# A change to a kernel

A Trainium2 kernel in Tile. Each change is traced through the code before it is run; then its result is given, and at the end why.

## The inputs

From the reference program:

~~~python
D_MODEL = 1024
BATCH = 1
SEQ = 512
DEPTH = 2
HEAD_DIM = 64
N_Q_HEADS = 8
N_KV_HEADS = 2
GQA_GROUP = N_Q_HEADS // N_KV_HEADS
WINDOW = 128
ROPE_THETA = 10000.0
RET_HEADS = 4
RET_QK_DIM = 128
RET_V_DIM = 2 * RET_QK_DIM
RET_CHUNK = 128
RET_THETA = 10000.0
D_FF = 4 * D_MODEL
EPS = 1e-6
ATT_Q = N_Q_HEADS * HEAD_DIM
ATT_KV = N_KV_HEADS * HEAD_DIM
RET_QK = RET_HEADS * RET_QK_DIM
RET_V = RET_HEADS * RET_V_DIM
SPLIT_SIZES = (ATT_Q, ATT_KV, ATT_KV, RET_QK, RET_QK, RET_V, RET_V, D_MODEL, D_MODEL)
W_IN = sum(SPLIT_SIZES)
SPLIT_POINTS = tuple(int(v) for v in np.cumsum(SPLIT_SIZES)[:-1])
GRID_W = 64
CTX_LEN = 256
D_MIX = D_MODEL
D_MLSTM = D_MIX // 2
D_NA = D_MIX - D_MLSTM
H_MLSTM = D_MLSTM // HEAD_DIM
H_NA = D_NA // HEAD_DIM
N_GATE = 4 * H_MLSTM
D_IN = 4 * D_MLSTM + 3 * D_NA + N_GATE
MLSTM_CHUNK = 64
NA_ROWS_MAX = 8
NA_COLS = 16
D_FF_2 = 4 * D_MODEL
N_MOD = 6
ROPE_BASE = 10000.0
F_BIAS_LO = 3.0
F_BIAS_HI = 6.0
_drawn_inputs = setup_inputs
def setup_inputs(seed=0):
    out = dict(first_inputs(seed))
    for name, value in second_inputs(seed + 1).items():
        if name != "x":
            out[name + "_2"] = value
    return out
def setup_inputs(seed=0):
    import zlib
    import numpy as np
    out = dict(_drawn_inputs(seed))
    spreads = {}
    factors = {'sinks': 6.938,
     'norm1_g_2': 5.777,
     'mlstm_norm_g_2': 8.0,
     'rpb_2': 8.0,
     'norm2_g_2': 4.381,
     'final_g_2': 2.844}
    for name, (base, spread) in spreads.items():
        noise = np.random.default_rng([zlib.crc32(name.encode()), seed]).standard_normal(out[name].shape)
        drawn = base * np.exp(spread * noise) if base else spread * noise
        out[name] = jnp.asarray(drawn.astype(out[name].dtype))
    for name, factor in factors.items():
        out[name] = (out[name] * factor).astype(out[name].dtype)
    return out
~~~

## The kernel

This version passes the check below. Parts that the changes do not touch are left out, as marked.

~~~python
import itertools
import numpy as np
import concourse.bass as bass
from concourse import mybir
F32 = mybir.dt.float32
F32R = mybir.dt.float32r
AF = mybir.ActivationFunctionType
ALU = mybir.AluOpType
AX = mybir.AxisListType
PSUM = bass.MemoryType.PSUM
NEG = -1.0e30
EPS = 1e-6
T = 512
D = 1024
KT = 8
NU = 53
FF = 4096
Z_IN = 6912
def host_constants():
    c = {}
    c["c_id"] = np.eye(128, dtype=np.float32)
    pos = np.arange(T, dtype=np.float64)
    p = np.arange(128)
    inv = 10000.0 ** (-(p % 32) / 32.0)
    ang = inv[:, None] * pos[None]
    sgn = np.where((p % 64) < 32, -1.0, 1.0)
    rope = np.stack([np.cos(ang), np.sin(ang) * sgn[:, None]], 1)
# ... lines 28 to 30 left out
    ret = np.stack([np.cos(ang), np.sin(ang) * sgn[:, None]], 1)
    c["c_rot"] = np.concatenate([rope, ret], 1).astype(np.float32)
# ... lines 33 to 46 left out
    c["c_axial"] = np.stack([np.cos(ang), np.sin(ang) * sgn[:, None]], 1).astype(np.float32)
# ... lines 48 to 55 left out
    for pr in range(4):
# ... lines 57 to 63 left out
    def patch(c0, w):
        return np.tile(np.arange(c0, c0 + w), 8)[None]
# ... lines 66 to 75 left out
def woven(main, nmain, side, nside):
    j = 0
    for i, _ in enumerate(main):
        while side is not None and j * nmain < (i + 1) * nside:
            j += 1
            if next(side, StopIteration) is StopIteration:
                side = None
        yield
    if side is not None:
        yield from side
def weave(main, nmain, side, nside):
    run(woven(main, nmain, side, nside))
def run(*gens):
# ... lines 89 to 94 stand in the diff
            if 0 <= i - d < n:
                stages[d](i - d)
        yield
def chain(*gens):
    for g in gens:
        yield from g
class Net:
    def __init__(self, tc, A, out):
        self.tc = tc
        self.nc = tc.nc
        self.A = A
# ... lines 106 to 108 left out
    def mark(self, label):
        if self.marks is not None:
            self.marks.append((self.nc.next_id(), label))
    def nm(self, base):
        self.n += 1
        return f"{base}_{self.n}"
    def pool(self, name, bufs=1, space=None):
        if space is None:
            return self.tc.tile_pool(name=name, bufs=bufs)
        return self.tc.tile_pool(name=name, bufs=bufs, space=space)
    def t(self, pool, shape, dt=F32, tag=None, bufs=None):
        tag = tag or self.nm("t")
        kw = {} if bufs is None else {"bufs": bufs}
        return pool.tile(shape, dt, name=self.nm(tag), tag=tag, **kw)
    def u(self, n=T, dt=F32):
        return self.t(self.up, [128, T], dt, "u")[:, :n]
# ... lines 125 to 148 left out
        nc.scalar.activation(hi, src, AF.Copy, scale=g)
        nc.vector.scalar_tensor_tensor(lo, src, g, hi.bitcast(F32), op0=ALU.mult, op1=ALU.subtract)
        return hi, lo
    def w_load(self, ap, kt, cols):
        st = self.t(self.wp, [128, 2048], F32, "wst", 2)
# ... lines 154 to 165 left out
    def w_tiles(self, ap, kt):
        C = ap.shape[1]
        per = 2048 // (kt * 128)
        for c0 in range(0, C, per * 128):
# ... lines 170 to 178 left out
    def gemm_t(self, w, xs, n, kt, order=None):
        wh, wl = w
        ps = self.ps("g")[:, :n]
        order = list(order or range(kt))
        for k in order:
            self.mm3(ps, wh[:, k], wl[:, k], xs[k][0], xs[k][1], k == order[0], k == order[-1])
        return ps
    def products(self, ap, xs, n, kt, sink, order=None):
        for i, w in enumerate(self.w_tiles(ap, kt)):
            sink(i, self.gemm_t(w, xs, n, kt, order))
            yield
    def tok_products(self, ap, xs, nb, evac):
        cols = ap.shape[1]
        kper = 1024 // cols
        ws = []
        for k0 in range(0, KT, kper):
            v = self.w_load(ap[k0 * 128 : (k0 + kper) * 128, :], kper, cols)
            ws.append(self.w_split(v, kper, cols))
        mm = self.nc.tensor.matmul
        for b in range(nb):
            ps = self.ps("g")[:, :cols]
            bs = slice(b * 128, (b + 1) * 128)
            for k in range(KT):
                wh, wl = ws[k // kper]
                kk = k % kper
                mm(out=ps, lhsT=xs[k][0][:, bs], rhs=wh[:, kk], start=k == 0, stop=False)
                mm(out=ps, lhsT=xs[k][0][:, bs], rhs=wl[:, kk], start=False, stop=False)
                mm(out=ps, lhsT=xs[k][1][:, bs], rhs=wh[:, kk], start=False, stop=k == KT - 1)
            evac(b, ps)
            yield
    def sq_acc(self, acc, src, first, n=T):
# ... lines 210 to 238 left out
    def rms_end(self, acc, square=False, n=T):
        nc = self.nc
        nb = n // 128
        ps = self.ps("t")
# ... lines 243 to 254 left out
    def transposes(self, srcs, n):
        for k in range(KT):
            ps = self.ps("g")
            for b in range(n // 128):
                self.nc.tensor.transpose(ps[:, b * 128 : (b + 1) * 128],
                                         srcs[b][k // 4][:, (k % 4) * 128 : (k % 4 + 1) * 128], self.ident)
            yield k, ps[:, :n]
    def load_tokens(self, ap, n):
        srcs = []
        for b in range(n // 128):
            srcs.append([self.u(), self.u()])
# ... lines 266 to 268 left out
    def get_x(self, d, n=T):
        src = self.packed(n)
        xs = []
        for k in range(KT):
            xs.append(next(src))
            self.nc.sync.dma_start(out=xs[k], in_=d[k])
        return xs
    def put_x(self, xs, d):
        for k in range(KT):
            self.nc.sync.dma_start(out=d[k], in_=xs[k])
    def swap_dma(self, dst, src, kind):
        dma = self.nc.sync.dma_start
        if kind == 0:
            for b in range(4):
                dma(out=dst[32 * b : 32 * b + 32], in_=src[32 * (b ^ 1) : 32 * (b ^ 1) + 32])
# ... lines 284 to 293 stand in the diff
        nc.vector.tensor_tensor(z, z, zs, op=ALU.add)
        return z
    def key_pairs(self, z, p0, n):
        nc = self.nc
        h2, l2 = self.pair(n)
        src = z[p0 : p0 + 64]
        nc.scalar.activation(h2[0:64], src, AF.Copy)
        nc.scalar.activation(h2[64:128], src, AF.Copy)
        same = h2[p0 : p0 + 64].bitcast(F32)
# ... lines 303 to 305 left out
    def query_stack(self, z, p0, n, perm=None):
        nc = self.nc
        qs = self.u(n, F32R)
        o = 64 - p0
        src = z[p0 : p0 + 64]
        a, b = qs[p0 : p0 + 64], qs[o : o + 64]
        if perm is not None:
            src, a, b = perm(src, False), perm(a, True), perm(b, True)
        nc.scalar.activation(a, src, AF.Copy)
        nc.vector.tensor_tensor(b, src, a.bitcast(F32), op=ALU.subtract)
        return qs
    def consts(self):
        nc, A = self.nc, self.A
        cp = self.cp
        self.ident = self.t(cp, [128, 128])
# ... lines 321 to 323 left out
    def attention(self, zq, zk, av, sink8, ao):
        nc = self.nc
        V = nc.vector
# ... lines 327 to 332 left out
        def scores(i):
# ... lines 334 to 344 left out
            S = self.ps("s").rearrange("p (j k) -> p j k", j=2)
            mx, den = pairs[p][:2]
            ss = self.u().rearrange("p (j k) -> p j k", j=2)
            nm = self.t(self.bp, [128, 2], F32, "nm", 3)
# ... lines 349 to 360 left out
        def turn(i):
            nb, k0, ss = units[i]
            pt = self.ps("t")
            for c in range(nb):
                for j in range(2):
                    nc.tensor.transpose(pt[:, (2 * c + j) * 128 : (2 * c + j + 1) * 128],
                                        ss[:, j, c * 128 : (c + 1) * 128], self.ident)
            P = self.u()
            if i % 2 == 0:
                nc.scalar.activation(P[:, : 256 * nb], pt[:, : 256 * nb], AF.Copy)
            else:
                V.tensor_copy(P[:, : 256 * nb], pt[:, : 256 * nb])
            units[i] = (nb, k0, P)
        def values(i):
# ... lines 375 to 384 left out
            if b == 3:
                mx, den, _ = pairs[p]
# ... lines 387 to 418 left out
        ps = self.ps("o")
# ... lines 420 to 435 left out
        nc.vector.tensor_tensor(z, ps, row, op=ALU.mult)
# ... lines 437 to 442 left out
        nc.vector.tensor_tensor(z, ps, row, op=ALU.mult)
        nc.scalar.activation(z, z, AF.Sigmoid)
        return z
    def mlp(self, w1, w2, xs, n, done, parts=4):
# ... lines 447 to 457 left out
    def first_block(self):
        nc, A = self.nc, self.A
        with self.pool("b1") as self.bp:
# ... lines 461 to 463 left out
            rows = self.u()
# ... lines 465 to 470 left out
            acc = self.u()
            xs, hs = [], []
# ... lines 473 to 485 left out
            for l in range(2):
                xs, acc, hs = self.hybrid(l, acc, hs, gm, sink8[:, 8 * l : 8 * l + 8])
        return xs, acc
    def final_norm(self, xs, acc, hx):
        _, row = self.rms_end(acc)
        yield
        acc = self.u()
        for k in range(KT):
            self.nc.vector.scalar_tensor_tensor(xs[k], xs[k], self.gm[:, 4, k : k + 1], row, op0=ALU.mult, op1=ALU.mult)
            self.sq_acc(acc, xs[k], k == 0)
            yield
        yield from self.modulate(xs, acc, self.mods[0], 0, 0, T, hx)
        self.put_x(xs, self.xd)
    def hybrid(self, l, acc, hs, gm, sink8):
        nc, A = self.nc, self.A
# ... lines 501 to 529 left out
        rt, gates, sg = [], [], []
# ... lines 531 to 545 left out
        for m in range(0, KT, 2):
# ... lines 547 to 549 left out
            cs = slice(128 * m, 128 * m + 256)
# ... lines 551 to 564 left out
        xs = self.get_x(self.xd)
        acc = self.u()
        hs = []
# ... lines 568 to 572 left out
        _, r2 = self.rms_end(acc, square=True)
        self.mark(f"mlp{l}")
        acc2 = self.u()
        nxt = []
# ... lines 577 to 601 left out
    def vec_cols(self):
        nc, A = self.nc, self.A
        self.vc = self.t(self.cp, [128, 2, 128])
        rows = self.u()
# ... lines 606 to 609 left out
        for i, nm in enumerate(("norm1_g_2", "norm2_g_2")):
# ... lines 611 to 614 left out
        ps = self.ps("t")
# ... lines 616 to 624 left out
        self.mods = [self.t(self.cp, [128, 48, 2]) for _ in range(2)]
    def modulation(self, l):
        nc, A = self.nc, self.A
# ... lines 628 to 630 left out
        for i in range(12):
# ... lines 632 to 645 left out
            nc.vector.tensor_reduce(red, pt.rearrange("p (m j c) -> p m c j", m=4, j=4)[:, :, 0:2, :], axis=AX.X, op=ALU.add)
            nc.vector.tensor_tensor(mod[:, 4 * i : 4 * i + 4], red,
                                    self.vc[:, 0, 48 * l + 4 * i : 48 * l + 4 * i + 4].unsqueeze(2).broadcast_to([128, 4, 2]),
                                    op=ALU.add)
            if i in (3, 9):
                w = 0 if i == 3 else 1
                sc = mod[:, 24 * w + 8 : 24 * w + 16, :]
                o = 96 + 16 * w + 8 * l
                nc.vector.scalar_tensor_tensor(sc, sc, 1.0, self.vc[:, 0, o : o + 8].unsqueeze(2).broadcast_to([128, 8, 2]),
                                               op0=ALU.add, op1=ALU.mult)
            yield
    def modulate(self, xs, acc, mod, which, c, n, hs):
        nc = self.nc
        _, row = self.rms_end(acc, n=n)
        sh = lambda k: mod[:, 24 * which + k, c : c + 1]
        sc = lambda k: mod[:, 24 * which + 8 + k, c : c + 1]
        if n != T:
            h = self.t(self.hp, [128, KT, 2, n], F32R, "hc", 1)
        yield
        for k in range(KT):
            t = self.u(n)
            nc.scalar.activation(t, xs[k], AF.Copy, scale=sc(k))
            (nc.gpsimd if k % 2 else nc.vector).tensor_tensor(t, t, row, op=ALU.mult)
            hi, lo = self.pair(n) if n == T else (h[:, k, 0], h[:, k, 1])
            nc.scalar.activation(hi, t, AF.Identity, bias=sh(k))
            nc.vector.scalar_tensor_tensor(lo, t, sh(k), hi.bitcast(F32), op0=ALU.add, op1=ALU.subtract)
            hs.append((hi, lo))
# ... lines 673 to 679 stand in the diff
        for i in range(4):
            nc.gpsimd.tensor_copy(st[:, :, 32 * i : 32 * i + 8], raw[:, :, 8 * i : 8 * i + 8])
        bias = self.t(self.bp, [128, 1], F32, "gb", 2)
        nc.gpsimd.memset(bias, 0.0)
        for i in range(4):
            nc.sync.dma_start(out=bias[32 * i : 32 * i + 8, :], in_=A["b_gate_2"][l, 8 * i : 8 * i + 8].unsqueeze(1),
                              allow_slow_non_contiguous=True)
        return self.w_split(st, KT, 128), bias
    def gate_rows(self, ps, bias, n, m0, res):
        nc = self.nc
        nch = n // 128
        V = nc.vector
        row = lambda: self.u(n)[0:64]
        ig = row()
        V.tensor_scalar(ig, ps[0:64], bias[0:64], None, op0=ALU.add)
        fz = row()
        V.tensor_scalar(fz, ps[64:128], bias[64:128], None, op0=ALU.add)
# ... lines 697 to 699 left out
        nc.scalar.activation(e, e, AF.Exp, scale=-1.0)
        s = row()
        V.tensor_scalar(s, e, 2.0, None, op0=ALU.add)
        V.reciprocal(s, s)
        V.tensor_tensor(s, s, e, op=ALU.mult)
        V.tensor_tensor(e, s, s, op=ALU.mult)
# ... lines 706 to 710 left out
        V.scalar_tensor_tensor(p, p, 1.0, s, op0=ALU.add, op1=ALU.mult)
        V.tensor_scalar(fz, fz, 0.0, None, op0=ALU.min)
# ... lines 713 to 722 left out
        V.tensor_tensor_scan(m[fw], fz[fw], ig[fw], i_fw, op0=ALU.add, op1=ALU.max)
        V.tensor_tensor_scan(m[bw, ::-1], fz[bw, ::-1], ig[bw, ::-1], i_bw, op0=ALU.add, op1=ALU.max)
        V.tensor_tensor_scan(b[fw], rst[fw], fz[fw], 0.0, op0=ALU.mult, op1=ALU.add)
# ... lines 726 to 728 left out
        V.tensor_tensor(a, b, m, op=ALU.subtract)
# ... lines 730 to 746 left out
        V.tensor_tensor(g(tmp), g(a), mb(0), op=ALU.add)
# ... lines 748 to 755 left out
        mend = self.t(self.bp, [64, 1], F32, "mend", 2)
        nc.gpsimd.memset(mend, 0.0)
        V.tensor_copy(mend[fw], m[fw, n - 1 : n])
        V.tensor_copy(mend[bw], m[bw, 0:1])
        dr = self.t(self.dp, [2, 64, T])
        nc.sync.dma_start(out=dr[0, :, :n], in_=a)
        nc.sync.dma_start(out=dr[1, :, :n], in_=e1[64:128])
        res += [dr, mend, e1, e2, we]
        yield
    def gate_cols(self, rows, n):
        nc = self.nc
        V = nc.vector
        nch = n // 128
        dr, mend, e1, e2, we = rows
        cols = self.t(self.bp, [128, 4, 4, 2, 8], F32, "gcols", 2)
        for c in range(nch):
            ps2 = self.ps("t")
            for i, e_ in enumerate((e1, e2)):
                nc.tensor.transpose(ps2[:, 128 * i : 128 * i + 128], e_[:, 128 * c : 128 * c + 128], self.ident)
            nc.scalar.activation(cols[:, c], ps2[:, :256].rearrange("p (q d h) -> p q d h", q=4, d=2)[:, :, :, 0:8], AF.Copy)
        psw = self.ps("t")
        sel = []
        for i in range(2):
            sel.append(self.u())
            nc.sync.dma_start(out=sel[i][0:64].rearrange("p (i c) -> p i c", i=4), in_=self.A["c_sel"][:, 4 * i : 4 * i + 4])
        for i in range(8):
            nc.tensor.matmul(out=psw[:, i * nch : (i + 1) * nch], lhsT=sel[i // 4][0:64, 128 * (i % 4) : 128 * (i % 4) + 128],
                             rhs=we[:, 0:nch], start=True, stop=True)
# ... lines 784 to 845 stand in the diff
            nc.sync.dma_start(out=W, in_=dr[0, r : r + 1, :n].broadcast_to([128, n]))
            nc.gpsimd.tensor_tensor(g(W), g(W), self.tri[:, d].unsqueeze(1).broadcast_to([128, nch, 128]), op=ALU.add)
# ... lines 848 to 853 stand in the diff
            if d == 0:
                S = Ss[i] = self.ps("s")
# ... lines 856 to 862 stand in the diff
            W = Ws.pop(i)
            o = self.ps("t")[:, : 65 * nch].rearrange("p (c e) -> p c e", e=65)
# ... lines 865 to 871 stand in the diff
            V.reciprocal(den, den)
            rb = den.unsqueeze(2).broadcast_to([128, nch, 64])
            if i % 4 == 0:
                Hs[p] = self.u(n)
            H = Hs[p].rearrange("p (c j e) -> p c j e", j=2, e=64)
            dst = H[:, :, j]
            if d == 0:
                V.tensor_tensor(dst, o[:, :, 0:64], rb, op=ALU.mult)
# ... lines 880 to 886 stand in the diff
            if i % 4 != 3:
                return
            ps = self.ps("t")
# ... lines 890 to 896 stand in the diff
        nch = n // 128
        nh = 2 * nch
        hv = H.rearrange("p (h e) -> p h e", e=64)
        wide = lambda ap: ap.unsqueeze(2).broadcast_to([128, nh, 64])
        mu, var, rs = [self.t(self.bp, [128, 8], F32, tag, 2)[:, :nh] for tag in ("mu", "var", "hrs")]
        V.tensor_reduce(mu, hv, axis=AX.X, op=ALU.add)
        V.tensor_scalar(mu, mu, -1.0 / 64, None, op0=ALU.mult)
        V.tensor_tensor(hv, hv, wide(mu), op=ALU.add)
        sq = self.u(n)
        nc.scalar.activation(sq, H, AF.Square)
        V.tensor_reduce(var, sq.rearrange("p (h e) -> p h e", e=64), axis=AX.X, op=ALU.add)
        for c in range(nch):
            cs = slice(128 * c, 128 * c + 128)
            nc.gpsimd.tensor_tensor(H[:, cs], H[:, cs], so[c][:, 128 * p : 128 * p + 128], op=ALU.mult)
        self.rstd_cols(rs, var, 64)
        V.tensor_tensor(hv, hv, wide(rs), op=ALU.mult)
    def out_gate(self, w, hs, n, l, so):
        nc = self.nc
        mg = self.u()
# ... lines 916 to 926 stand in the diff
            res.append(next(src))
            self.nc.scalar.activation(res[-1], ps, AF.Copy, scale=scale)
        return self.products(w, hs, n, KT, sink)
# ... lines 930 to 936 stand in the diff
                w[:, c0 : c0 + 256], hs, nch,
                lambda b, ps: nc.scalar.activation(va[:, b, c0 // 64 : c0 // 64 + 4, 0:64],
                                                   ps.rearrange("p (h e) -> p h e", e=64), AF.Copy))
    def na_pair(self, tag="o"):
        return self.ps(tag).rearrange("p (b j e) -> p b j e", j=2, e=64)
    def na_norm(self, po, den, nb):
        V = self.nc.vector
        V.reciprocal(den[:, 0:nb], den[:, 0:nb])
        ot = self.u(128 * nb)
        V.tensor_tensor(ot.rearrange("p (b e) -> p b e", e=64), po[:, 0:nb].rearrange("p b j e -> p (b j) e"),
                        den[:, 0:nb].rearrange("p b j -> p (b j)").unsqueeze(2).broadcast_to([128, 2 * nb, 64]), op=ALU.mult)
        return ot
    def na_finish(self, ot, nb, perm, ys):
# ... lines 950 to 952 left out
        for b in range(nb):
            nc.tensor.transpose(pt[:, 128 * b : 128 * b + 128], ot[:, 128 * b : 128 * b + 128], self.ident)
        hi, lo = self.pair(n)
        src = pt[:, :n]
        a, b_, s = (hi, lo, src) if perm is None else (perm(hi, False), perm(lo, False), perm(src, True))
        nc.scalar.activation(a, s, AF.Copy)
        nc.vector.tensor_tensor(b_, s, a.bitcast(F32), op=ALU.subtract)
        ys.append((hi, lo))
    def na_ctx(self, zq, zk, vc, ys):
# ... lines 962 to 966 left out
        def scores(i):
# ... lines 968 to 975 left out
            S = self.ps("s")[:, 0:256]
# ... lines 977 to 984 left out
        def turn(i):
            P = units[i]
            pt = self.ps("t")
            for c in range(2):
                nc.tensor.transpose(pt[:, 128 * c : 128 * c + 128], P[:, 128 * c : 128 * c + 128], self.ident)
            PT = units[i] = self.u(256)
            nc.vector.tensor_copy(PT, pt[:, 0:256])
# ... lines 992 to 1007 left out
    def bias_table(self, l, h):
        nc = self.nc
        raw = self.t(self.bp, [128, 8, 32], F32, "braw", 2)
# ... lines 1011 to 1018 left out
        for c0, w in ((16, 16), (8, 8), (8, 8), (0, 16), (16, 16), (0, 16), (8, 8), (16, 8)):
# ... lines 1020 to 1023 left out
    def na_x(self, l, zq, zk, V, zkc, vc, ys):
# ... lines 1025 to 1039 left out
        def prep(h):
            p, p0 = h // 2, 64 * (h % 2)
            heads[h] = (self.key_pairs(zk[p], p0, T), self.key_pairs(zkc[p], p0, 256),
                        self.query_stack(zq[p], p0, T, perm), self.bias_table(l, h))
        def scores(i):
# ... lines 1045 to 1053 left out
            S = self.ps("s")
# ... lines 1055 to 1064 left out
            nc.vector.tensor_tensor_reduce(S[:, 256:512], S[:, 256:512], tb[:, o : o + 256], 1.0, mx[:, 0:1],
                                           ALU.add, ALU.max, mx[:, 1:2])
            nc.vector.tensor_scalar(mx[:, 1:2], mx[:, 1:2], -1.0, None, op0=ALU.mult)
            P = units[i] = self.u()
            nc.scalar.activation(P, S, AF.Exp, bias=mx[:, 1:2], accum_out=pairs[h // 2][0][:, b, h % 2 : h % 2 + 1])
        def turn(i):
            P = units[i]
            pt = self.ps("t")
            for c in range(4):
                nc.tensor.transpose(pt[:, 128 * c : 128 * c + 128], P[:, 128 * c : 128 * c + 128], self.ident)
            PT = units[i] = self.u()
            nc.scalar.activation(PT[:, 0:224], pt[:, 0:224], AF.Copy)
            nc.vector.tensor_copy(PT[:, 224:512], pt[:, 224:512])
        def values(i):
# ... lines 1079 to 1081 left out
            if i % 8 == 0:
                pairs[p].append(self.na_pair())
            den, po = pairs[p]
            out = po[:, b, h % 2]
            hs = slice(64 * h, 64 * h + 64)
            _, v0, v1 = blocks[b]
            for c, v in enumerate((vc[0], vc[1], V[v0], V[v1])):
                mm(out=out, lhsT=PT[:, 128 * c : 128 * c + 128], rhs=v[:, hs], start=c == 0, stop=c == 3)
            if i % 8 == 7:
                pairs[p] = self.na_norm(po, den, 4)
        def finish(i):
# ... lines 1093 to 1099 stand in the diff
            z = self.u()
            g = ps.rearrange("p (r c) -> p r c", c=64)
            nc.scalar.activation(z[:, 0:384].rearrange("p (b r c) -> p r b c", b=3, r=8),
                                 g[:, :, 8:56].rearrange("p r (b c) -> p r b c", c=16), AF.Copy)
            nc.vector.tensor_copy(z[:, 384:448].rearrange("p (r c) -> p r c", r=8), g[:, :, 0:8])
# ... lines 1105 to 1164 stand in the diff
        def add(m, ps):
            V.scalar_tensor_tensor(xs[m], ps, mod[:, 16 + m, c : c + 1], xs[m], op0=ALU.mult, op1=ALU.add)
            self.sq_acc(acc, xs[m], m == 0, n)
        return acc, self.products(self.A["w_out_2"][l], ys, n, KT, add, [4, 5, 6, 7, 0, 1, 2, 3])
    def mlp2(self, l, xs, hs, mod, c, n, acc, parts):
        V = self.nc.vector
        def done(q, m, ps):
            V.scalar_tensor_tensor(xs[m], ps, mod[:, 40 + m, c : c + 1], xs[m], op0=ALU.mult, op1=ALU.add)
            if q == parts - 1:
                self.sq_acc(acc, xs[m], m == 0, n)
        return self.mlp(self.A["w_mlp1_2"][l], self.A["w_mlp2_2"][l], hs, n, done, parts)
    def ctx_start(self):
        nc = self.nc
        self.cacc = self.u(256)
        src = self.packed(256)
        xc = []
        for k, ps in self.transposes(self.load_tokens(self.A["ctx_2"][0], 256), 256):
            xc.append(next(src))
            nc.vector.tensor_copy(xc[k], ps)
            self.sq_acc(self.cacc, xc[k], k == 0, 256)
        yield
        self.put_x(xc, self.cd)
        self.hc = []
        yield from self.modulate(xc, self.cacc, self.mods[0], 0, 1, 256, self.hc)
    def second_block(self, xs, acc):
        C = 256
        with self.pool("b2") as self.bp:
            self.tri = self.const_load("c_tri", [128, 2, 128])
# ... lines 1193 to 1242 stand in the diff
            self.mark("xmlp1")
            xacc = self.u()
            run(self.mlp2(1, xs, hx, mods[1], 0, T, xacc, 4))
            self.mark("end")
            _, row = self.rms_end(xacc)
            for k in range(KT):
                self.nc.vector.scalar_tensor_tensor(xs[k], xs[k], self.vc[:, 1, 16 + k : 17 + k], row,
                                                    op0=ALU.mult, op1=ALU.mult)
            self.store_x(xs, self.out[0])
    def mix_in(self, l, ys):
        xs = self.get_x(self.xd)
        acc, g = self.mix_out(l, xs, ys, self.mods[l], 0, T)
        run(g)
        hx = []
        return xs, hx, self.modulate(xs, acc, self.mods[l], 1, 0, T, hx)
    def const_load(self, nm, sh):
        t = self.t(self.bp, sh)
        self.nc.sync.dma_start(out=t, in_=self.A[nm])
        return t
    def build(self):
        P = self.pool
        with P("cc") as self.cp, P("ww") as self.wp, P("hh") as self.hp, P("ss") as self.sp, P("uu", NU) as self.up, \
# ... lines 1265 to 1267 left out
            self.xd = [self.t(self.dp, [128, T]) for _ in range(KT)]
            self.cd = [self.t(self.dp, [128, 256]) for _ in range(KT)]
# ... lines 1270 to 1287 left out
~~~

## The check

Each version is built for the chip and then run in the instruction-level simulator with its race detector on. The run must end, and the outputs must be finite and agree with the reference within bounds. A version can fail by a data race, a semaphore race, a deadlock, NaN or inf, wrong values, a read of memory that it has not written, or a refusal by the build. The simulator fills memory that was never written with NaN and refuses most reads of bytes that still belong to an earlier tile. Tile gives a tile its slot at its first write; tiles of one tag take their slots in the order in which the code first writes them, while other ready work may be reordered; a deadlock over slots is found when the kernel is built. The race detector takes semaphore waits and drains, with what follows from them, as order. Queue order serves between TensorE's matmuls and transposes, except in the row-tile case below; on another engine it does not order a compute instruction's write after an earlier compute instruction's read, whatever the distance. It also counts as data races, when nothing orders them, two engines on one PSUM bank and 32-partition quadrant, reads included; two matmuls from different row tiles of one tiling mode into one bank and quadrant; and two Pool instructions in which different Q7 cores both read or both write the same 16 partitions, the cores being counted from each operand's start partition. A wait on an engine's compute instruction covers its earlier compute instructions. Most reads of SBUF or PSUM bytes last written under another tensor's name are refused, padding included.

## Change 1, to the kernel above

~~~diff
--- before.py
+++ after.py
@@ -89,6 +89,10 @@
     for g in gens:
         for _ in g:
             pass
+def mesh(*parts):
+    order = sorted(((i + 0.5) / n, k) for k, (_, n) in enumerate(parts) for i in range(n))
+    for _, k in order:
+        next(parts[k][0], None)
 def staged(n, *stages):
     for i in range(n + len(stages) - 1):
         for d in reversed(range(len(stages))):
@@ -284,10 +288,10 @@
         else:
             dma(out=dst[0:128:2], in_=src[1:128:2])
             dma(out=dst[1:128:2], in_=src[0:128:2])
-    def rotate(self, ps, cos, sin, kind):
+    def rotate(self, ps, cos, sin, kind, scale=1.0):
         nc = self.nc
         z, zs = self.u(), self.u()
-        nc.scalar.activation(z, ps, AF.Copy)
+        nc.scalar.activation(z, ps, AF.Copy, scale=scale)
         self.swap_dma(zs, z, kind)
         nc.vector.tensor_tensor(z, z, cos, op=ALU.mult)
         nc.gpsimd.tensor_tensor(zs, zs, sin, op=ALU.mult)
@@ -673,7 +677,7 @@
             yield
     def gate_weights(self, w_in, l):
         nc, A = self.nc, self.A
-        raw = self.t(self.bp, [128, KT, 32], F32, "gw", 1)
+        raw = self.u(256).rearrange("p (k c) -> p k c", k=KT)
         nc.sync.dma_start(out=raw, in_=w_in[:, 3584:3616].rearrange("(k p) c -> p k c", p=128))
         st = self.t(self.wp, [128, 2048], F32, "wst", 2)[:, :1024].rearrange("p (k c) -> p k c", k=KT)
         nc.gpsimd.memset(st, 0.0)
@@ -784,62 +788,60 @@
         wc = self.t(self.bp, [128, 8, 4], F32, "wc", 2)
         V.tensor_copy(wc[:, :, 0:nch], psw[:, 0 : 8 * nch].rearrange("p (i c) -> p i c", c=nch))
         return dr, cols, wc, mend
-    def mlstm_states(self, km, vaug, gates, C, n, st):
+    def states(self, s, n, C, st):
         nc = self.nc
         V = nc.vector
-        dr, cols, wc, mend = gates
+        km, va = s["km"], s["va"]
+        _, cols, wc, _ = s["gates"]
         nch = n // 128
-        kt = []
-        for c in range(nch):
+        new = st["C"] = self.t(self.bp, [128, 4, 2, 65], F32, "C", 2)
+        kt, vw, St = {}, {}, {}
+        def turn(p):
             ps = self.ps("t")
-            for i in range(4):
-                nc.tensor.transpose(ps[:, 128 * i : 128 * i + 128], km[i][:, 128 * c : 128 * c + 128], self.ident)
-            kt.append(self.u())
-            nc.scalar.activation(kt[c], ps, AF.Copy)
-        St = self.t(self.bp, [128, 4, 2, 4, 65], F32, "St", 1)
-        for d in range(2):
-            s0 = 0 if d == 0 else nch - 1
-            if C is None:
-                nc.gpsimd.memset(St[:, :, d, s0], 0.0)
-            else:
-                nc.gpsimd.tensor_copy(St[:, :, d, s0], C[:, :, d])
-        newC = self.t(self.bp, [128, 4, 2, 65], F32, "C", 2)
-        for step in range(nch):
+            for c in range(nch):
+                nc.tensor.transpose(ps[:, 128 * c : 128 * c + 128], km[p][:, 128 * c : 128 * c + 128], self.ident)
+            kt[p] = self.u(n)
+            nc.scalar.activation(kt[p], ps[:, :n], AF.Copy)
+            hs = slice(2 * p, 2 * p + 2)
+            vw[p] = [self.t(self.bp, [128, 4, 2, 65], F32, "vw", 3) for _ in range(2)]
             for d in range(2):
-                c = step if d == 0 else nch - 1 - step
-                vw = self.t(self.bp, [128, 8, 65], F32, "vw", 2)
-                nc.gpsimd.tensor_tensor(vw, vaug[:, c], cols[:, c, 2, d].unsqueeze(2).broadcast_to([128, 8, 65]), op=ALU.mult)
+                nc.gpsimd.tensor_tensor(vw[p][d][:, 0:nch], va[:, :, hs],
+                                        cols[:, 0:nch, 2, d, hs].unsqueeze(3).broadcast_to([128, nch, 2, 65]), op=ALU.mult)
+        def chain_(p):
+            S = St[p] = self.t(self.bp, [128, 2, 4, 65], F32, "St", 2)
+            for d in range(2):
+                s0 = 0 if d == 0 else nch - 1
+                if C is None:
+                    nc.gpsimd.memset(S[:, d, s0], 0.0)
+                else:
+                    nc.gpsimd.tensor_copy(S[:, d, s0], C[:, p, d])
                 ps = self.ps("t")
-                for h in range(8):
-                    p0 = 64 * (h % 2)
-                    nc.tensor.matmul(out=ps[p0 : p0 + 64, 65 * (h // 2) : 65 * (h // 2) + 65],
-                                     lhsT=kt[c][:, 64 * h : 64 * h + 64], rhs=vw[:, h], start=True, stop=True)
-                for p in range(4):
-                    nxt = c + 1 if d == 0 else c - 1
-                    dst = newC[:, p, d] if step == nch - 1 else St[:, p, d, nxt]
-                    V.scalar_tensor_tensor(dst, St[:, p, d, c], wc[:, 2 * p + d, c : c + 1], ps[:, 65 * p : 65 * p + 65],
+                for c in range(nch):
+                    for h in range(2):
+                        nc.tensor.matmul(out=ps[64 * h : 64 * h + 64, 65 * c : 65 * c + 65],
+                                         lhsT=kt[p][:, 128 * c + 64 * h : 128 * c + 64 * h + 64], rhs=vw[p][d][:, c, h],
+                                         start=True, stop=True)
+                order = list(range(nch)) if d == 0 else list(range(nch - 1, -1, -1))
+                for i, c in enumerate(order):
+                    dst = S[:, d, order[i + 1]] if i < nch - 1 else new[:, p, d]
+                    V.scalar_tensor_tensor(dst, S[:, d, c], wc[:, 2 * p + d, c : c + 1], ps[:, 65 * c : 65 * c + 65],
                                            op0=ALU.mult, op1=ALU.add)
-                yield
-        st["C"], st["m"], st["St"] = newC, mend, St
-    def mlstm_out(self, km, qm, vaug, gates, n, st, so, ys):
+        return turn, chain_, St
+    def mlstm_states(self, s, n, st):
+        turn, chain_, _ = self.states(s, n, None, st)
+        return staged(4, turn, chain_)
+    def mlstm(self, s, n, C, st, so, ys):
         nc = self.nc
         V = nc.vector
-        dr, cols, _, _ = gates
-        St = st["St"]
+        km, qm, vaug = s["km"], s["qm"], s["va"]
+        dr, cols, _, _ = s["gates"]
         nch = n // 128
         g = lambda ap: ap.rearrange("p (c t) -> p c t", t=128)
+        turn_k, chain_, St = self.states(s, n, C, st)
         qw, Ws, Ss, Hs = {}, {}, {}, {}
+        idle = lambda i: None
         def weights(i):
             p, j, d = i // 4, i // 2 % 2, i % 2
-            if i % 4 == 0:
-                qw[p] = []
-                for e in range(2):
-                    wb = self.u(n)
-                    for h in range(2):
-                        r = 32 * e + 2 * p + h
-                        nc.sync.dma_start(out=wb[64 * h : 64 * h + 64], in_=dr[1, r : r + 1, :n].broadcast_to([64, n]))
-                    V.scalar_tensor_tensor(wb, wb, 0.125, qm[p], op0=ALU.mult, op1=ALU.mult)
-                    qw[p].append(wb)
             h = 2 * p + j
             r = 32 * d + h
             W = Ws[i] = self.u(n)
@@ -848,6 +850,21 @@
             for c in range(nch):
                 cs = slice(128 * c, 128 * c + 128)
                 nc.scalar.activation(W[:, cs], W[:, cs], AF.Exp, bias=cols[:, c, 0, d, h : h + 1])
+            if i % 4 == 0:
+                turn_k(p)
+        def prepare(i):
+            if i % 4:
+                return
+            p = i // 4
+            qw[p] = []
+            for e in range(2):
+                wb = self.u(n)
+                for h in range(2):
+                    r = 32 * e + 2 * p + h
+                    nc.sync.dma_start(out=wb[64 * h : 64 * h + 64], in_=dr[1, r : r + 1, :n].broadcast_to([64, n]))
+                V.tensor_tensor(wb, wb, qm[p], op=ALU.mult)
+                qw[p].append(wb)
+            chain_(p)
         def scores(i):
             p, j, d = i // 4, i // 2 % 2, i % 2
             p0 = 64 * j
@@ -856,7 +873,7 @@
                 for c in range(nch):
                     cs = slice(128 * c, 128 * c + 128)
                     nc.tensor.matmul(out=S[:, cs], lhsT=km[p][p0 : p0 + 64, cs], rhs=qm[p][p0 : p0 + 64, cs], start=True, stop=True)
-            V.scalar_tensor_tensor(Ws[i], Ss[i - d][:, :n], 0.125, Ws[i], op0=ALU.mult, op1=ALU.mult)
+            V.tensor_tensor(Ws[i], Ws[i], Ss[i - d][:, :n], op=ALU.mult)
         def outs(i):
             p, j, d = i // 4, i // 2 % 2, i % 2
             h, p0 = 2 * p + j, 64 * j
@@ -865,7 +882,7 @@
             for c in range(nch):
                 cs = slice(128 * c, 128 * c + 128)
                 nc.tensor.matmul(out=o[:, c], lhsT=W[:, cs], rhs=vaug[:, c, h], start=True, stop=False)
-                nc.tensor.matmul(out=o[:, c], lhsT=qw[p][d][p0 : p0 + 64, cs], rhs=St[p0 : p0 + 64, p, d, c], start=False, stop=True)
+                nc.tensor.matmul(out=o[:, c], lhsT=qw[p][d][p0 : p0 + 64, cs], rhs=St[p][p0 : p0 + 64, d, c], start=False, stop=True)
             den = self.t(self.bp, [128, 4], F32, "mden", 3)[:, :nch]
             V.scalar_tensor_tensor(den, o[:, :, 64], -1.0, cols[:, 0:nch, 3, d, h], op0=ALU.mult, op1=ALU.max)
             V.tensor_tensor(den, den, o[:, :, 64], op=ALU.max)
@@ -880,7 +897,7 @@
             else:
                 tv = self.u(n)[:, : 64 * nch].rearrange("p (c e) -> p c e", e=64)
                 V.tensor_tensor(tv, o[:, :, 0:64], rb, op=ALU.mult)
-                V.tensor_tensor(dst, dst, tv, op=ALU.add)
+                nc.gpsimd.tensor_tensor(dst, dst, tv, op=ALU.add)
             if i % 4 == 3:
                 self.head_norm(Hs[p], p, so, n)
         def turn(i):
@@ -890,7 +907,7 @@
             for c in range(nch):
                 nc.tensor.transpose(ps[:, 128 * c : 128 * c + 128], Hs[i // 4][:, 128 * c : 128 * c + 128], self.ident)
             ys.append(self.split(ps[:, :n], n))
-        return staged(16, weights, lambda i: None, scores, lambda i: None, outs, lambda i: None, lambda i: None, turn)
+        return staged(16, weights, prepare, scores, idle, outs, idle, idle, turn)
     def head_norm(self, H, p, so, n):
         nc = self.nc
         V = nc.vector
@@ -916,11 +933,11 @@
         nc.sync.dma_start(out=mg, in_=self.A["mlstm_norm_g_2"][l].unsqueeze(0).broadcast_to([128, T]))
         so += [self.u() for _ in range(n // 128)]
         for c0 in range(0, T, 256):
-            yield from self.tok_products(
-                w[:, 1536 + c0 : 1792 + c0], hs, n // 128,
-                lambda b, ps: nc.scalar.activation(so[b][:, c0 : c0 + 256], ps, AF.Sigmoid))
-        for b in range(n // 128):
-            nc.gpsimd.tensor_tensor(so[b], so[b], mg, op=ALU.mult)
+            cs = slice(c0, c0 + 256)
+            def sink(b, ps):
+                nc.scalar.activation(so[b][:, cs], ps, AF.Sigmoid)
+                nc.gpsimd.tensor_tensor(so[b][:, cs], so[b][:, cs], mg[:, cs], op=ALU.mult)
+            yield from self.tok_products(w[:, 1536 + c0 : 1792 + c0], hs, n // 128, sink)
     def proj(self, w, hs, n, res, scale=1.0):
         src = self.packed(n)
         def sink(i, ps):
@@ -930,7 +947,7 @@
     def v_aug(self, w, hs, n, st):
         nc = self.nc
         nch = n // 128
-        va = st["va"] = self.t(self.bp, [128, 4, 8, 65], F32, "va", 1)[:, :nch]
+        va = st["va"] = self.t(self.bp, [128, nch, 8, 65], F32, f"va{nch}", 1)
         nc.gpsimd.memset(va[:, :, :, 64:65], 1.0)
         for c0 in range(0, T, 256):
             yield from self.tok_products(
@@ -1093,7 +1110,7 @@
             if i % 8 == 7:
                 self.na_finish(pairs[i // 8], 4, perm, ys)
         return staged(32, scores, lambda i: None, turn, lambda i: None, values, finish)
-    def na_values(self, w, hs, V):
+    def na_values(self, w, hs, V, c0):
         nc = self.nc
         zs = []
         def sink(i, ps):
@@ -1105,60 +1122,67 @@
             nc.vector.tensor_copy(z[:, 448:512].rearrange("p (r c) -> p r c", r=8), g[:, :, 56:64])
             zs.append(z)
         yield from self.products(w, hs, T, KT, sink)
-        for b in range(4):
+        for b in range(0, 4, 2):
             ps = self.ps("t")
             for i in range(4):
-                nc.tensor.transpose(ps[:, 128 * i : 128 * i + 128], zs[i][:, 128 * b : 128 * b + 128], self.ident)
-            V.append(self.u())
-            nc.scalar.activation(V[b], ps, AF.Copy)
+                t = 128 * (b + i // 2)
+                nc.tensor.transpose(ps[:, 128 * i : 128 * i + 128], zs[i % 2][:, t : t + 128], self.ident)
+            for i in range(2):
+                nc.scalar.activation(V[b + i][:, c0 : c0 + 256], ps[:, 256 * i : 256 * i + 256], AF.Copy)
     def tok_values(self, w, hs, v):
         nc = self.nc
         v += [self.u() for _ in range(2)]
         for c0 in range(0, T, 256):
             yield from self.tok_products(w[:, c0 : c0 + 256], hs, 2,
                                          lambda b, ps: nc.scalar.activation(v[b][:, c0 : c0 + 256], ps, AF.Copy))
-    def na_proj(self, l, hs, n, s, need_out=True):
+    def ctx_na_proj(self, l, hs, s, need_out=True):
         w = self.A["w_in_2"][l]
         s["k"], s["v"], s["q"] = [], [], []
-        yield from self.proj(w[:, 2560:3072], hs, n, s["k"])
-        if n == T:
-            yield from self.na_values(w[:, 3072:3584], hs, s["v"])
-        else:
-            yield from self.tok_values(w[:, 3072:3584], hs, s["v"])
+        yield from self.proj(w[:, 2560:3072], hs, 256, s["k"])
+        yield from self.tok_values(w[:, 3072:3584], hs, s["v"])
         if need_out:
-            yield from self.proj(w[:, 2048:2560], hs, n, s["q"], 0.125)
-    def ml_proj(self, l, hs, n, s, m0, need_out=True):
-        nc, A = self.nc, self.A
-        w = A["w_in_2"][l]
-        gw, bias = self.gate_weights(w, l)
-        ps = self.gemm_t(gw, hs, n, KT)
+            yield from self.proj(w[:, 2048:2560], hs, 256, s["q"], 0.125)
+    def gates(self, l, hs, n, m0):
+        gw, bias = self.gate_weights(self.A["w_in_2"][l], l)
         rows = []
-        gates = self.gate_rows(ps, bias, n, m0, rows)
-        next(gates)
-        yield
-        if n == T:
-            rope = [self.u(), self.u()]
-            for i in range(2):
-                nc.sync.dma_start(out=rope[i], in_=A["c_axial"][:, i])
-        for nm, c0 in (("km", 512), ("qm", 0)):
+        steps = self.gate_rows(self.gemm_t(gw, hs, n, KT), bias, n, m0, rows)
+        next(steps)
+        return rows, steps
+    def ctx_ml_proj(self, l, hs, s, need_out=True):
+        w = self.A["w_in_2"][l]
+        rows, steps = self.gates(l, hs, 256, None)
+        yield
+        s["km"], s["qm"] = [], []
+        yield from woven(chain(self.proj(w[:, 512:1024], hs, 256, s["km"]), self.v_aug(w[:, 1024:1536], hs, 256, s)),
+                         3, steps, 3)
+        s["gates"] = self.gate_cols(rows, 256)
+        if need_out:
+            yield from self.proj(w[:, 0:512], hs, 256, s["qm"], 0.125)
+    def x_proj(self, l, hs, s, m0, so):
+        nc = self.nc
+        w = self.A["w_in_2"][l]
+        for nm in ("k", "q", "km", "qm"):
             s[nm] = []
-            if nm == "qm" and not need_out:
-                continue
-            if n == T:
-                g = self.products(w[:, c0 : c0 + 512], hs, n, KT,
-                                  lambda i, ps: s[nm].append(self.rotate(ps, rope[0], rope[1], 0)))
-            else:
-                g = self.proj(w[:, c0 : c0 + 512], hs, n, s[nm])
-            if nm == "km":
-                yield from woven(chain(g, self.v_aug(w[:, 1024:1536], hs, n, s)), 3, gates, 3)
-                s["gates"] = self.gate_cols(rows, n)
-            else:
-                yield from g
-    def ml_run(self, s, n, st, so=None, ys=None):
-        m0C = st.get("C")
-        yield from self.mlstm_states(s["km"], s["va"], s["gates"], m0C, n, st)
-        if ys is not None:
-            yield from self.mlstm_out(s["km"], s["qm"], s["va"], s["gates"], n, st, so, ys)
+        rows, steps = self.gates(l, hs, T, m0)
+        yield
+        s["v"] = [self.u() for _ in range(4)]
+        rope = [self.u(), self.u()]
+        for i in range(2):
+            nc.sync.dma_start(out=rope[i], in_=self.A["c_axial"][:, i])
+        og = self.out_gate(w, hs, T, l, so)
+        for half in range(2):
+            at = lambda c: w[:, c + 256 * half : c + 256 * half + 256]
+            yield from woven(chain(self.proj(at(2560), hs, T, s["k"]),
+                                   self.na_values(at(3072), hs, s["v"], 256 * half),
+                                   self.proj(at(2048), hs, T, s["q"], 0.125)), 1, steps, 1)
+            if half == 0:
+                yield from self.v_aug(w[:, 1024:1536], hs, T, s)
+            for nm, c, scale in (("km", 512, 1.0), ("qm", 0, 0.125)):
+                yield from self.products(at(c), hs, T, KT,
+                                         lambda i, ps: s[nm].append(self.rotate(ps, rope[0], rope[1], 0, scale)))
+                if half == 0 and nm == "km":
+                    s["gates"] = self.gate_cols(rows, T)
+            yield from itertools.islice(og, 4)
     def mix_out(self, l, xs, ys, mod, c, n):
         V = self.nc.vector
         acc = self.u(n)
@@ -1193,50 +1217,69 @@
             self.win = self.const_load("c_win", [128, 768])
             mods = self.mods
             hc = self.hc
-            sc, stc, sx = {}, {}, {}
-            ym, yn, so = [], [], []
+            sc, stc = {}, {}
+            ymc, ync, soc = [], [], []
             w = self.A["w_in_2"]
             self.mark("ctxna0")
             hx = []
-            weave(self.na_proj(0, hc, C, sc), 12, self.final_norm(xs, acc, hx), 18)
-            weave(chain(self.ml_proj(0, hc, C, sc, None), self.out_gate(w[0], hc, C, 0, so)), 17,
-                  self.na_ctx(sc["q"], sc["k"], sc["v"], yn), 19)
-            self.mark("xna0")
-            weave(self.na_proj(0, hx, T, sx), 12, self.ml_run(sc, C, stc, so, ym), 25)
+            mesh((self.ctx_na_proj(0, hc, sc), 12), (self.final_norm(xs, acc, hx), 18))
+            na = self.na_ctx(sc["q"], sc["k"], sc["v"], ync)
+            mesh((chain(self.ctx_ml_proj(0, hc, sc), self.out_gate(w[0], hc, C, 0, soc)), 17), (na, 12))
+            self.mark("xa0")
+            sx, st = {}, {}
+            ym, yn, so = [], [], []
+            mc = self.mlstm(sc, C, None, stc, soc, ymc)
+            pr = self.x_proj(0, hx, sx, sc["gates"][3], so)
+            mesh((pr, 15), (na, 7), (mc, 23))
+            run(na, mc)
+            self.mark("xb0")
             xc = self.get_x(self.cd, C)
-            cacc, g = self.mix_out(0, xc, ym + yn, mods[0], 1, C)
+            cacc, g = self.mix_out(0, xc, ymc + ync, mods[0], 1, C)
+            na = self.na_x(0, sx["q"], sx["k"], sx["v"], sc["k"], sc["v"], yn)
+            mesh((pr, 4), (g, 8), (na, 13))
             run(g)
-            self.mark("xnab0")
-            ym, yn, so = [], [], []
-            weave(chain(self.ml_proj(0, hx, T, sx, stc["m"]), self.out_gate(w[0], hx, T, 0, so)), 25,
-                  self.na_x(0, sx["q"], sx["k"], sx["v"], sc["k"], sc["v"], yn), 35)
-            self.mark("xml0")
+            self.mark("xc0")
+            ml = self.mlstm(sx, T, stc["C"], st, so, ym)
             hc = []
-            run(self.modulate(xc, cacc, mods[0], 1, 1, C, hc))
+            mesh((pr, 10), (ml, 8), (self.modulate(xc, cacc, mods[0], 1, 1, C, hc), 10))
             cacc = self.u(C)
             cm = self.mlp2(0, xc, hc, mods[0], 1, C, cacc, 8)
-            weave(itertools.islice(cm, 84), 84, self.ml_run(sx, T, stc, so, ym), 29)
+            mesh((pr, 4), (na, 12))
+            mesh((pr, 4), (na, 6), (ml, 4))
+            run(pr)
+            self.mark("xd0")
+            mesh((cm, 70), (na, 7), (ml, 12))
+            run(na, ml)
             self.mark("xout0")
             xs, hx, g = self.mix_in(0, ym + yn)
-            weave(cm, 44, g, 9)
+            mesh((cm, 58), (g, 10))
+            run(cm)
             self.mark("xmlp0")
             hc = []
             xacc = self.u()
-            weave(self.mlp2(0, xs, hx, mods[0], 0, T, xacc, 4), 64, self.modulate(xc, cacc, mods[1], 0, 1, C, hc), 9)
+            mesh((self.mlp2(0, xs, hx, mods[0], 0, T, xacc, 4), 65), (self.modulate(xc, cacc, mods[1], 0, 1, C, hc), 10))
             self.mark("ctx1")
-            sc, stc, sx = {}, {}, {}
+            sc, stc, sx, st = {}, {}, {}, {}
             ym, yn, so = [], [], []
             hx = []
-            weave(chain(self.na_proj(1, hc, C, sc, False), self.ml_proj(1, hc, C, sc, None, False)), 8,
-                  self.modulate(xs, xacc, mods[1], 0, 0, T, hx), 9)
+            mesh((chain(self.ctx_na_proj(1, hc, sc, False), self.ctx_ml_proj(1, hc, sc, False)), 18),
+                 (self.modulate(xs, xacc, mods[1], 0, 0, T, hx), 10))
             self.put_x(xs, self.xd)
-            self.mark("xna1")
-            weave(self.na_proj(1, hx, T, sx), 12, self.ml_run(sc, C, stc), 4)
-            self.mark("xnab1")
+            self.mark("xa1")
+            pr = self.x_proj(1, hx, sx, sc["gates"][3], so)
+            mesh((pr, 7), (self.mlstm_states(sc, C, stc), 6))
+            self.mark("xb1")
             na = self.na_x(1, sx["q"], sx["k"], sx["v"], sc["k"], sc["v"], yn)
-            weave(self.ml_proj(1, hx, T, sx, stc["m"]), 17, itertools.islice(na, 20), 20)
-            self.mark("xml1")
-            weave(self.ml_run(sx, T, stc, so, ym), 29, woven(na, 5, self.out_gate(w[1], hx, T, 1, so), 8), 15)
+            mesh((pr, 12), (na, 13))
+            self.mark("xc1")
+            ml = self.mlstm(sx, T, stc["C"], st, so, ym)
+            mesh((pr, 10), (ml, 8))
+            mesh((pr, 4), (na, 12))
+            mesh((pr, 4), (na, 6), (ml, 4))
+            run(pr)
+            self.mark("xd1")
+            mesh((na, 7), (ml, 12))
+            run(na, ml)
             self.mark("xout1")
             xs, hx, g = self.mix_in(1, ym + yn)
             run(g)
~~~

### Trace

1. Hunks in order.
- `mesh` is added: it calls `next` on each part exactly n times.
- `rotate` gains `scale`.
- The `gw` tile (1,024 B) moves to tag `u`.
- `mlstm_states` and `mlstm_out` become `states`, `mlstm_states` and `mlstm`. `vw` becomes [128,4,2,65] with 3 bufs, `St` becomes [128,2,4,65] with 2 bufs, and `C` stays at 2.
- `prepare` and `chain_` enter the stages. The 0.125 factor moves out of `weights` and `scores`.
- `outs` reads `St[p]`, and one add moves to Pool.
- `out_gate` multiplies by `mg` per block.
- `va` gets one tag per `nch`.
- `na_values` works by halves.
- `na_proj`, `ml_proj` and `ml_run` give way to `ctx_na_proj`, `gates`, `ctx_ml_proj` and `x_proj`.
- `second_block` replaces `weave` by `mesh`.

2. Space. `gw` saves 1,024 B. `vw` goes from 4,160 to 6,240, `St` from 8,320 to 4,160, and `va` from 8,320 to 8,320 + 4,160. The net is about +1 KiB before padding. The full total cannot be formed because other tiles are unseen.

3. `vw` slots. In `mlstm`, `turn_k(p)` runs at tick 4p and `chain_(p)` at tick 4p+1. Each pair is read by the matmuls before the next pair is first written at 4p+4. With three slots, pair 0 takes slots 0 and 1, and pair 1 takes 2 and 0. The reads of slot 0 were issued at tick 1, so no wait cycle forms. In `staged(4, turn, chain_)` the reversed order puts `chain_(0)` before `turn(1)`, so the same holds.

4. `St` slots. `St[p]` is first written at tick 4p+1 and last read by `outs(4p+3)` at tick 4p+7. `St[p+2]` is first written at 4p+9. Two slots suffice. For nch=4, direction 0 starts at `s0`=0 and writes 1, 2, 3, then `new[:, p, 0]`. Direction 1 starts at 3 and writes 2, 1, 0, then `new[:, p, 1]`. Every column read has been written.

5. PSUM in `chain_`. Outputs sit at columns 65c, up to 260, inside one 512-column bank. Each product is single with `start=True`, so clearing bits destroys no partial sum. K is 128 for both column halves, so there is one row tile. The vector op takes one PSUM input.

6. Scale. `qm` now carries 0.125 from `rotate(..., scale)` or `proj(..., 0.125)`. `wb * qm` and `Ws * S` each contain it once, which equals the old product. The Pool add on `dst` and `tv` has both operands in SBUF, which is legal.

7. Does every `mesh` count reach the code after the last yield? `ctx_na_proj` yields 4+4+4=12, with no code after. `ctx_ml_proj` yields 1+8+4 and `out_gate` 4, giving 17, with `gate_cols` earlier. In layer 1 without outputs the chain has 8+9=17 yields, and `gate_cols` comes after the 17th. The count there is 18, so it runs. This takes the side `steps` as finished within eight turns; some of its yields are in lines left out.

8. `x_proj`: 1+6+8=15, then 2+2=4, then 4+6=10, then 4, then 4. These match the counts 15, 4, 10, 4, 4. `gate_cols` runs on the 18th `next`, before `mlstm(sx, ...)` reads `s["gates"]`. For `ml` with count 8, the last tick is 7: it needs `km[1]`, `qm[1]` and `so` columns 0–127, which exist. Tick 8 needs `km[2]`, written by the preceding `mesh((pr, 4), (na, 12))`. Where `na_x` calls `prep` is left out.

9. `final_norm` with count 18. The first yield follows `rms_end` (next 1). The loop over `KT` yields 8 times (nexts 2–9). `modulate` yields once before its loop (next 10) and once per k, since the `yield` shown just before `gate_weights` is at loop depth (nexts 11–18). Then comes `self.put_x(xs, self.xd)`, which needs the 19th `next`. `order` holds exactly 18 entries for that part, and `mesh` has no draining step. The generator is an unnamed argument, so nothing resumes it. The removed `weave` ended with `yield from side`, and that had run the store.

10. Is the missing store replaced elsewhere? The only other printed `put_x(xs, self.xd)` in `second_block` stands after the layer 1 modulation. Between them, `mix_in(0, ...)` does `xs = self.get_x(self.xd)`. Thus it reads `self.xd` without the first block's final-normed x.

11. What do those bytes hold? `self.xd` is created once in `build`. `hybrid` reads it by `self.get_x(self.xd)` for both of its layers, in a version that passes, so the first block has written it under the same names. The putting lines are unseen, but reading unwritten data would have failed before. The bytes are therefore the stream stored for a first-block layer: finite, owned and ordered, but stale. The residual of the second block then starts from x before the last layer's mixing and before the final norm gain, while `hx` came from the right one. `mix_out` adds the projection onto this wrong base, and the later layer carries it to the output.

12. Other counts. `modulate` at 10 covers its 9 yields, `mlp2` at 65 covers 64 plus one, `cm`, `na`, `ml`, `mc` and `g` are drained or overcounted, and the layer 1 `put_x` is called outright. The `u` pool has 53 slots. The longer lives (`gw` in `u`, `sx` lists beside context tiles, `so` early) cannot be summed with lines left out, so a slot deadlock remains possible but unshown.

13. Weighing. The lost `put_x` in step 9 follows on every schedule, and it leaves a stale DRAM residual rather than an unwritten one. A slot shortage would be met earlier at build but is only possible. The forecast is finite wrong values.

Verdict before the run: it gives wrong values (chance of passing: 4 in 100).

### Result

The version deadlocked.

~~~text
DeadlockException: Deadlock detected!
Tile va4_4377_24347 (needed by I-24348, InstMemset from kernel.py::951) is waiting for a slot of tag 'va4' of pool 'b2' (bufs=1); all of that tag's slots are held by va4_2701_14665.
Tile St_3219_17516 (needed by I-17517, InstTensorCopy from kernel.py::817) is waiting for a slot of tag 'St' of pool 'b2' (bufs=2); all of that tag's slots are held by St_2995_16217, St_3037_16516.
Tile btab_3119_16993 (needed by I-16994, InstTensorTensor from kernel.py::1038) is waiting for a slot of tag 'btab' of pool 'b2' (bufs=2); all of that tag's slots are held by btab_2927_15880, btab_3081_16784.
Tile vw_3207_17438 (needed by I-17440, InstTensorTensor from kernel.py::808) is waiting for a slot of tag 'vw' of pool 'b2' (bufs=3); all of that tag's slots are held by vw_3024_16447, vw_3025_16448, vw_3206_17437.
Tile braw_3187_17334 (needed by I-17335, InstDMACopy from kernel.py::1032) is waiting for a slot of tag 'braw' of pool 'b2' (bufs=2); all of that tag's slots are held by braw_3118_16984, braw_3155_17166.
Tile u_3023_16445 (needed by I-16446, InstActivation from kernel.py::804) is waiting for a slot of tag 'u' of pool 'uu' (bufs=53); all of that tag's slots are held by u_2293_12705, u_2300_12749, u_2301_12750, u_2327_12887, u_2328_12888, u_2331_12920, u_2332_12921, u_2334_12927, u_2335_12928, u_2342_12967, u_2343_12968, u_2348_13004, u_2349_13005, u_2351_13011, u_2352_13012, u_2359_13051, u_2360_13052, u_2365_13088, u_2366_13089, u_2577_14105, u_2578_14106, u_2579_14107, u_2580_14108, u_2581_14109, u_2582_14110, u_2801_15193, u_2802_15196, u_2803_15199, u_2804_15202, u_2863_15532, u_2922_15857, [cut]
Tile g_3071_16721 (needed by I-16722, InstMatmult from kernel.py::180) is waiting for a slot of tag 'g' of pool 'pg' (bufs=3); all of that tag's slots are held by g_3029_16457, g_3043_16556, g_3055_16637.
[cut]
~~~

## Trying a fix

The message says u_3023, the copy into `kt[p]`, finds all 53 `u` slots taken; its holder list is cut. The neighbours vw_3024, vw_3025 and St_3037 place it in `turn_k(1)`, tick 4 of `ml` in `mesh((pr, 10), (ml, 8), ...)`. There `hx` keeps 16 tiles, `v` 4, `rope` 2, `xc` likely 4, `mg` and `so` 5, while `na` is paused after 13 ticks with head, probability and output tiles, and `ml` adds `W`, `qw` and `H`. Those paused tiles are freed only by later code. That line sets it off, with the early `islice(og, 4)`. A repair must lower the overlapping lives: finish `na` before `ml`, and make the gate last. More slots would need unseen space. Step 9's lost `put_x` is a second fault, and needs count 19.

~~~diff
--- before.py
+++ after.py
@@ -1183,5 +1183,5 @@
                 if half == 0 and nm == "km":
                     s["gates"] = self.gate_cols(rows, T)
-            yield from itertools.islice(og, 4)
+        yield from og
     def mix_out(self, l, xs, ys, mod, c, n):
         V = self.nc.vector
@@ -1223,5 +1223,5 @@
             self.mark("ctxna0")
             hx = []
-            mesh((self.ctx_na_proj(0, hc, sc), 12), (self.final_norm(xs, acc, hx), 18))
+            mesh((self.ctx_na_proj(0, hc, sc), 12), (self.final_norm(xs, acc, hx), 19))
             na = self.na_ctx(sc["q"], sc["k"], sc["v"], ync)
             mesh((chain(self.ctx_ml_proj(0, hc, sc), self.out_gate(w[0], hc, C, 0, soc)), 17), (na, 12))
@@ -1242,12 +1242,13 @@
             ml = self.mlstm(sx, T, stc["C"], st, so, ym)
             hc = []
-            mesh((pr, 10), (ml, 8), (self.modulate(xc, cacc, mods[0], 1, 1, C, hc), 10))
+            mesh((pr, 6), (self.modulate(xc, cacc, mods[0], 1, 1, C, hc), 10))
             cacc = self.u(C)
             cm = self.mlp2(0, xc, hc, mods[0], 1, C, cacc, 8)
-            mesh((pr, 4), (na, 12))
-            mesh((pr, 4), (na, 6), (ml, 4))
+            mesh((na, 14))
+            mesh((pr, 4), (na, 10))
+            mesh((pr, 8), (ml, 4))
             run(pr)
             self.mark("xd0")
-            mesh((cm, 70), (na, 7), (ml, 12))
+            mesh((cm, 70), (ml, 19))
             run(na, ml)
             self.mark("xout0")
@@ -1274,10 +1275,9 @@
             self.mark("xc1")
             ml = self.mlstm(sx, T, stc["C"], st, so, ym)
-            mesh((pr, 10), (ml, 8))
-            mesh((pr, 4), (na, 12))
-            mesh((pr, 4), (na, 6), (ml, 4))
+            mesh((pr, 6))
+            mesh((pr, 4), (na, 24))
+            mesh((pr, 8), (ml, 4))
             run(pr)
             self.mark("xd1")
-            mesh((na, 7), (ml, 12))
             run(na, ml)
             self.mark("xout1")
~~~

With `ml` absent until `na` ends, and `so` and `mg` absent until the last eight products, the peak comes to about 52 of 53 `u` slots while two heads of `na` overlap. The 37 turns of `x_proj` stay 15+4+6+4+8, and the 37 ticks of `na` 13+24. Count 19 reaches `put_x`. The main risk is a tile in left-out lines of `na_x` or `mlp` that lifts the peak over 53; padding and space are unchanged. Chance of passing: 66 in 100.

The patched version passed the check.

The run confirms that the shorter overlap fits the check; the patched version was not run on a chip. It cures the shortage and gives up the meshing of `ml` with `na`. The forecast's peak of 52 slots rests on left-out lines, and neither the late gate, the layer 1 hunk nor count 19 was tested alone. Loading `rope` anew just before each half's rotations in `x_proj` would free its two slots in between; whether two slots would be enough is not shown.

## Why change 1 failed

The deciding rule is Tile's: tiles of one tag are first written in code order, and a slot returns only after its tile's last use. If every slot is held by tiles whose last use lies behind a blocked first write, none can return.

Before the change, layer 0 ran `na_x` to its end together with the second projection and the gate, and the `ml_run` on `sx` began after them, when `hx` was no longer needed.

The second fault has its own rule: code after a generator's last `yield` runs only on one further `next`. The old `weave` ended with `yield from side`, which supplied it; `mesh` supplies exactly its count.

On a chip. The build stops while the instructions are being ordered, so no program exists and nothing reaches a chip.

The trace in hindsight. Step 12 passed over the cause. It named "`gw` in `u`, `sx` lists beside context tiles, `so` early", then said the 53 slots could not be summed. A floor could be formed for tick 4 of `ml` from printed lines, with one `u` tile taken for each half that `pair`, whose lines are left out, returns: the 16 halves of `hx`, `v` 4, `rope` 2, `so` 4, `mg` 1, and those tiles of `k`, `q`, `km` and `qm` that still have a reader, before `xc`, the context keys and values and any temporary.

Steps 3 and 4 closed `vw` and `St` by issue order alone, without asking whether `kt[p] = self.u(n)` could get its slot. Their slot arithmetic holds. Step 13 therefore ranked a run-time fault above one met during the build.

Steps 9 and 10 recount correctly. The patched version has `final_norm(xs, acc, hx), 19)`, so that fault is gone there. The finite stale values of step 11 were not run.

To carry over. When a change interleaves more generators over one shared tag, list at each mesh the tiles that live across it and compare that floor, plus the temporaries of every suspended generator, with the tag's slots, before ranking any run-time fault.
